# A change to a kernel

A Trainium2 kernel in Tile for eight cores. Each change is traced through the code before it is run; then its result is given, and at the end why.

## The inputs

From the reference program:

~~~python
D_MODEL = 1024
BATCH = 1
SEQ = 1024
DEPTH = 1
GRID_W = 64
CTX_LEN = 256
FOURIER_WIDTH = D_MODEL // 2
FOURIER_GROUPS = 4
FOURIER_GROUP_DIM = FOURIER_WIDTH // FOURIER_GROUPS
LRU_WIDTH = D_MODEL
LRU_HEADS = 8
LRU_HEAD_DIM = LRU_WIDTH // LRU_HEADS
LRU_CONV_W = 4
LRU_C = 8.0
N_DIR = 2
D_FF = 2816
N_MOD = 6
RMS_EPS = 1e-6
IN_WIDTH = FOURIER_WIDTH + 2 * LRU_WIDTH + 2 * D_MODEL
kernel_name = "fourier_rglru_convffn_hybrid_dit"
_drawn_inputs = setup_float32
def setup_float32(seed: int = 0) -> dict:
    key = jax.random.key(0)
    ks = jax.random.split(key, 24)
    f32 = jnp.float32
    L, D, R, F = DEPTH, D_MODEL, LRU_WIDTH, FOURIER_WIDTH
    def nrm(k, shape, scale):
        return jax.random.normal(k, shape, f32) * scale
    a_target = jax.random.uniform(ks[12], (L, N_DIR, R), f32, 0.9, 0.999)
    sig = a_target ** (1.0 / LRU_C)
    lru_lambda = jnp.log(sig) - jnp.log1p(-sig)
    return {
        "x": nrm(ks[0], (BATCH, SEQ, D), 1.0),
        "c": nrm(ks[1], (BATCH, D), 1.0),
        "ctx": nrm(ks[2], (BATCH, CTX_LEN, D), 1.0),
        "c_ctx": nrm(ks[3], (D,), 1.0),
        "mod_w": nrm(ks[4], (L, D, N_MOD * D), 0.5 * D ** -0.5),
        "mod_b": nrm(ks[5], (L, N_MOD * D), 0.02),
        "norm1_g": 1.0 + nrm(ks[6], (L, D), 0.02),
        "norm2_g": 1.0 + nrm(ks[7], (L, D), 0.02),
        "w_in": nrm(ks[8], (L, D, IN_WIDTH), D ** -0.5),
        "lru_conv_w": nrm(ks[9], (L, LRU_CONV_W, R), LRU_CONV_W ** -0.5),
        "lru_conv_b": nrm(ks[10], (L, R), 0.02),
        "lru_ga_w": nrm(ks[11], (L, N_DIR, LRU_HEADS, LRU_HEAD_DIM, LRU_HEAD_DIM), LRU_HEAD_DIM ** -0.5),
        "lru_ga_b": nrm(ks[13], (L, N_DIR, R), 0.02),
        "lru_gx_w": nrm(ks[14], (L, N_DIR, LRU_HEADS, LRU_HEAD_DIM, LRU_HEAD_DIM), LRU_HEAD_DIM ** -0.5),
        "lru_gx_b": nrm(ks[15], (L, N_DIR, R), 0.02),
        "lru_lambda": lru_lambda,
        "w_fourier": nrm(ks[16], (L, F, D), F ** -0.5),
        "w_lru_out": nrm(ks[17], (L, R, D), R ** -0.5),
        "w_o": nrm(ks[18], (L, D, D), D ** -0.5),
        "ffn_w_up": nrm(ks[19], (L, D, 2 * D_FF), D ** -0.5),
        "ffn_conv_w": nrm(ks[20], (L, 3, 3, 2 * D_FF), 1.0 / 3.0),
        "ffn_conv_b": nrm(ks[21], (L, 2 * D_FF), 0.02),
        "ffn_w_down": nrm(ks[22], (L, D_FF, D), D_FF ** -0.5),
        "final_g": 1.0 + nrm(ks[23], (D,), 0.02),
    }
def setup_float32(seed=0):
    import zlib
    import numpy as np
    out = dict(_drawn_inputs(seed))
    spreads = {}
    factors = {'ctx': 2.944,
     'norm1_g': 6.526,
     'norm2_g': 8.0,
     'lru_ga_b': 8.0,
     'lru_gx_b': 8.0,
     'ffn_conv_b': 8.0,
     'final_g': 2.915}
    for name, (base, spread) in spreads.items():
        noise = np.random.default_rng([zlib.crc32(name.encode()), seed]).standard_normal(out[name].shape)
        drawn = base * np.exp(spread * noise) if base else spread * noise
        out[name] = __import__('jax').numpy.asarray(drawn.astype(out[name].dtype))
    for name, factor in factors.items():
        out[name] = (out[name] * factor).astype(out[name].dtype)
    return out
def setup_inputs():
    return {k: jnp.asarray(v).astype(jnp.bfloat16) for k, v in setup_float32(0).items()}
~~~

## The kernel

This version passes the check below. Lines that stand in the diff are not repeated here, as marked.

~~~python
import numpy as np
import concourse.bass as bass
from concourse import mybir
bf = mybir.dt.bfloat16
f32 = mybir.dt.float32
ACT = mybir.ActivationFunctionType
ALU = mybir.AluOpType
AX = mybir.AxisListType
M3 = ("core_a", "core_b", "hbm")
G8 = [list(range(8))]
EPS = 1e-6
def input_shard_spec():
    return {
        "c": (None, M3),
        "c_ctx": (M3,),
        "mod_w": (None, M3, None),
        "lru_conv_w": (None, None, M3),
        "lru_conv_b": (None, M3),
        "lru_ga_w": (None, None, M3, None, None),
        "lru_gx_w": (None, None, M3, None, None),
        "lru_ga_b": (None, None, M3),
        "lru_gx_b": (None, None, M3),
# ... lines 23 to 34 stand in the diff
    cd = np.cos(ang) / np.sqrt(128.0)
    sd = np.sin(ang) / np.sqrt(128.0)
    ch = np.stack([np.concatenate([cd[:, 64 * h:64 * h + 64], sd[:, 64 * h:64 * h + 64]], 1) for h in range(2)], 0)
    ident = np.eye(128)
    i64 = np.concatenate([np.eye(64), np.eye(64)], 0)
    sgn = np.where(np.arange(128) % 2 == 0, 1.0, -1.0)[:, None]
    misc = np.concatenate([ident, i64, sgn, np.ones((128, 1))], 1)
    b16 = mybir.dt.np(bf) if hasattr(mybir.dt, "np") else None
    if b16 is None:
        import ml_dtypes
        b16 = ml_dtypes.bfloat16
    return [np.ascontiguousarray(a).astype(b16) for a in (tok.reshape(128, -1), ch, misc)]
def kernel(tc, ins, outs):
    nc = tc.nc
    out = outs[0]
    tok_np, ch_np, misc_np = _tables()
    tok_d = nc.inline_tensor(tok_np, name="toktab")
    ch_d = nc.inline_tensor(ch_np, name="chtab")
# ... lines 53 to 66 stand in the diff
        def big(dt=f32):
# ... lines 68 to 177 stand in the diff
        V.tensor_copy(pAT[:], pA[:, 0:24])
# ... lines 179 to 232 stand in the diff
        for t in range(4):
            V.tensor_scalar(cwd[:, t, :], ident, pBT[:, 24 + t:25 + t], None, ALU.mult)
        hb_ = T([128, 4], f32, "hb_")
        V.tensor_scalar(hb_[:], pBT[:, 29:33], 0.5, None, ALU.mult)
        spt = T([128, 6], f32, "spt")
        S.activation(spt[:, 0:2], pBT[:, 33:35], ACT.Abs)
        S.activation(spt[:, 0:2], spt[:, 0:2], ACT.Exp, scale=-1.0)
        S.activation(spt[:, 0:2], spt[:, 0:2], ACT.Ln, bias=1.0)
        V.tensor_scalar(spt[:, 2:4], pBT[:, 33:35], -1.0, 0.0, ALU.mult, ALU.max)
        V.tensor_tensor(spt[:, 0:2], spt[:, 0:2], spt[:, 2:4], ALU.add)
        k4 = T([128, 2], f32, "k4")
        k8 = T([128, 2], f32, "k8")
        V.tensor_scalar(k4[:], spt[:, 0:2], -4.0, None, ALU.mult)
        V.tensor_scalar(k8[:], spt[:, 0:2], -8.0, None, ALU.mult)
        zc = T([128, 259], bf, "zc")
        zx = T([128, 1027], bf, "zx")
        for t_ in (zc, zx):
            n_ = t_.shape[1]
            GP.memset(t_[:, 0:2], 0.0)
# ... lines 252 to 263 stand in the diff
            PE.matmul(pcc[:, 0:256], lhsT=cwd[:, t, :], rhs=zc[:, t:t + 256], start=(t == 0), stop=(t == 3))
        S.activation(u[:, 0:256], pcc[:, 0:256], ACT.Identity, bias=pBT[:, 28:29])
        V.tensor_copy(u[:, 1280:1536], u[:, 0:256])
        pu = big()
        for h in range(2):
            for t in range(4):
                PE.matmul(pu[:, 512 * h:512 * h + 512], lhsT=cwd[:, t, :], rhs=zx[:, 512 * h + t:512 * h + t + 512], start=(t == 0), stop=(t == 3))
            if h == 0:
                S.activation(u[:, 256:768], pu[:, 0:512], ACT.Identity, bias=pBT[:, 28:29])
            else:
                V.tensor_scalar(u[:, 768:1280], pu[:, 512:1024], pBT[:, 28:29], None, ALU.add)
        tr_, ti_ = [], []
        for d in range(2):
            base = 0 if d == 0 else 256
            lat0 = 256 if d == 0 else 0
            ctx0 = 0 if d == 0 else 1024
            for wname, wt, lst, bi in (("r", ga, tr_, d), ("i", gx, ti_, 2 + d)):
                pg = big()
                pg2 = sm()
                PE.matmul(pg2[:, 0:256], lhsT=wt[:, d, :], rhs=u[:, 0:256], start=True, stop=True)
                for h in range(2):
                    PE.matmul(pg[:, 512 * h:512 * h + 512], lhsT=wt[:, d, :], rhs=u[:, 256 + 512 * h:768 + 512 * h], start=True, stop=True)
                tt = T([128, 1280], f32 if wname == "r" else bf, f"t{wname}{d}")
                S.activation(tt[:, ctx0:ctx0 + 256], pg2[:, 0:256], ACT.Tanh, scale=0.5, bias=hb_[:, bi:bi + 1])
                S.activation(tt[:, lat0:lat0 + 1024], pg[:], ACT.Tanh, scale=0.5, bias=hb_[:, bi:bi + 1])
                lst.append(tt)
        aa, bb, hh = [], [], []
        for d in range(2):
            a_ = tr_[d]
            m_ = T([128, 1280], f32, f"m{d}")
            S.activation(m_[:], tr_[d][:], ACT.Exp, scale=k8[:, d:d + 1], bias=k8[:, d:d + 1])
            S.activation(a_[:], tr_[d][:], ACT.Exp, scale=k4[:, d:d + 1], bias=k4[:, d:d + 1])
            V.tensor_scalar(m_[:], m_[:], 1.0, -1e-12, ALU.subtract, ALU.min)
            aa.append((a_, m_))
        for d in range(2):
            a_, m_ = aa[d]
            v_ = ti_[d]
            V.scalar_tensor_tensor(v_[:], ti_[d][:], 1.0, u[:, 256 * d:256 * d + 1280], ALU.add, ALU.mult)
            q_ = T([128, 1280], bf, f"q{d}")
            S.activation(q_[:], m_[:], ACT.Sqrt, scale=-0.25)
            V.tensor_tensor(q_[:], q_[:], v_[:], ALU.mult)
            h_ = q_
            if d == 0:
                V.tensor_tensor_scan(h_[:], a_[:], q_[:], 0.0, ALU.mult, ALU.add)
            else:
                V.tensor_tensor_scan(h_[:, ::-1], a_[:, ::-1], q_[:, ::-1], 0.0, ALU.mult, ALU.add)
            hh.append(h_)
        RT = T([128, 1024], bf, "RT")
        V.tensor_tensor(RT[:], hh[0][:, 256:1280], hh[1][:, 0:1024], ALU.add)
        pf = big()
# ... lines 314 to 374 stand in the diff
            for h in range(2):
                PE.matmul(pgb[:, 512 * h:512 * h + 512], lhsT=ones8[:], rhs=pay3a[:, 1024 * q + 512 * h:1024 * q + 512 * h + 512], start=True, stop=True)
            S.activation(gb[:, 1024 * q:1024 * q + 1024], pgb[:], ACT.Copy, scale=0.5 if q == 0 else 1.0)
        mt2 = T([128, 16], f32, "mt2")
        V.tensor_reduce(mt2[:], pay2a[:].rearrange("p r c -> p c r"), axis=AX.X, op=ALU.add)
        V.tensor_tensor(mt2[:], mt2[:], pBT[:, 8:24], ALU.add)
        A2 = T([128, 8], f32, "A2")
        V.scalar_tensor_tensor(A2[:], mt2[:, 8:16], 1.0, pBT[:, 0:8], ALU.add, ALU.mult)
        cvd = T([128, 2, 9, 3, 64], bf, "cvd")
        for gv in range(2):
            for t in range(9):
                for i in range(3):
                    col = (35 + 18 * gv + 2 * t + i) if i < 2 else (71 + 9 * gv + t)
                    GP.tensor_scalar(cvd[:, gv, t, i, :], i64, pBT[:, col:col + 1], 1.0, ALU.mult, ALU.mult)
        ups = []
        for i in range(3):
            up = T([128, 2, 18, 66], bf, f"ups{i}")
            for gv in range(2):
                GP.memset(up[:, gv, 0:18:17, :], 0.0)
                GP.memset(up[:, gv, 1:17, 0:66:65], 0.0)
            ups.append(up)
        wdv = ins["ffn_w_down"][0].rearrange("(r n) d -> n r d", n=352)
        wd = []
        def load_wd(i):
            w_ = T([128, 8, 1024], bf, f"wd{i}")
# ... lines 400 to 406 stand in the diff
        mT = T([128, 1024], bf, "mT")
        m2T = T([128, 1024], bf, "m2T")
        pft = big()
# ... lines 410 to 421 stand in the diff
        st2 = T([128, 8], f32, "st2")
        for h in range(2):
            hs = slice(512 * h, 512 * h + 512)
            for k in range(8):
                PE.matmul(po[:, hs], lhsT=mT[:, 128 * k:128 * k + 128], rhs=wo[:, k, hs], start=(k == 0), stop=(k == 7))
            V.tensor_tensor(x1[:, hs], po[:, hs], gb[:, hs], ALU.mult)
# ... lines 428 to 435 stand in the diff
        h2T = T([128, 2, 8, 64], bf, "h2T")
        for k in range(8):
# ... lines 438 to 450 stand in the diff
                for c in range(2):
                    for k in range(8):
                        PE.matmul(pu_[:, 512 * c:512 * c + 512], lhsT=wup[:, k, gv, 128 * i:128 * i + 128],
                                  rhs=h2a[c][:, :, 64 * k:64 * k + 64], start=(k == 0), stop=(k == 7))
                    o = ups[i][:, gv, 1 + 8 * c:9 + 8 * c, 1:65]
                    iv = pu_[:, 512 * c:512 * c + 512].rearrange("p (y x) -> p y x", x=64)
                    if c == 0:
                        S.copy(o, iv)
                    else:
                        V.tensor_copy(o, iv)
            pcv = []
            for gv in range(2):
                pq = big()
                up = ups[i][:, gv]
                for t in range(9):
                    dy, dx = t // 3, t % 3
                    for r in range(2):
                        for c in range(2):
                            PE.matmul(pq[64 * c:64 * c + 64, 512 * r:512 * r + 512],
                                      lhsT=cvd[64 * r:64 * r + 64, gv, t, i, :],
                                      rhs=up[64 * r:64 * r + 64, 8 * c + dy:8 * c + dy + 8, dx:dx + 64],
                                      start=(t == 0), stop=(t == 8))
                pcv.append(pq)
            gl = T([128, 2, 512], bf, f"gl{i}")
            for r in range(2):
                cg = 89 + 2 * i + r
# ... lines 477 to 484 stand in the diff
                for h in range(2):
                    PE.matmul(pd[:, 512 * h:512 * h + 512], lhsT=Gall[:, i, R].rearrange("p c f -> p (c f)"), rhs=wd[i][:, R, 512 * h:512 * h + 512],
                              start=(i == 0 and R == 0), stop=(i == 2 and R == 7))
        for h in range(2):
            hs = slice(512 * h, 512 * h + 512)
            t2 = T([128, 512], f32, f"t2{h}")
            V.tensor_tensor(t2[:], pd[:, hs], gb[:, 1024 + 512 * h:1536 + 512 * h], ALU.mult)
# ... lines 492 to 503 stand in the diff
~~~

## The check

Each version is built for the chip and then run in the instruction-level simulator with its race detector on. The run must end, and the outputs must be finite and agree with the reference within bounds. A version can fail by a data race, a semaphore race, a deadlock, NaN or inf, wrong values, a read of memory that it has not written, or a refusal by the build. The simulator fills memory that was never written with NaN and refuses most reads of bytes that still belong to an earlier tile. Tile gives a tile its slot at its first write; tiles of one tag take their slots in the order in which the code first writes them, while other ready work may be reordered; a deadlock over slots is found when the kernel is built.

## Change 1, to the kernel above

~~~diff
--- before.py
+++ after.py
@@ -23,12 +23,13 @@
         "lru_lambda": (None, None, M3),
     }
 def _tables():
-    t = np.arange(1024)[:, None].astype(np.float64)
+    t = np.arange(512)[:, None].astype(np.float64)
     n = np.arange(512)[None, :].astype(np.float64)
     ang = 2 * np.pi * ((t * n) % 1024) / 1024
     cn = np.cos(ang) / 32.0
     sn = -np.sin(ang) / 32.0
-    tok = np.stack([cn, sn], 0).reshape(2, 8, 128, 512).transpose(2, 1, 0, 3)
+    sn[0, :] = np.where(np.arange(512) % 2 == 0, 1.0, -1.0) / 32.0
+    tok = np.stack([cn, sn], 0).reshape(2, 4, 128, 512).transpose(2, 1, 0, 3)
     d = np.arange(128)[:, None].astype(np.float64)
     k = np.arange(128)[None, :].astype(np.float64)
     ang = 2 * np.pi * ((d * k) % 128) / 128
@@ -53,14 +54,15 @@
     misc_d = nc.inline_tensor(misc_np, name="misctab")
     pid = nc.sync.partition_id()
     from contextlib import ExitStack
+    es2 = ExitStack()
     with ExitStack() as es:
         P = es.enter_context(tc.sbuf_pool(name="main", bufs=1))
         PS = es.enter_context(tc.psum_pool(name="ps", bufs=3))
         PS1 = es.enter_context(tc.psum_pool(name="ps1", bufs=2))
-        SH = {"xs": "S1", "wr": "S1", "fall": "S1", "hT": "S2", "wd0": "S2", "toks": "S3", "wd1": "S3", "wo": "S4", "wd2": "S4",
+        SH = {"wr": "S1", "fall": "S1", "hTa": "S2", "wd0": "S2", "wd1": "S3", "wo": "S4", "wd2": "S4",
               "mw2": "H0", "h2a0": "H0", "wf": "H1", "h2a1": "H1", "ups0": "F0", "tr0": "F0", "ups1": "F1", "tr1": "F1",
               "ups2": "F2", "m0": "F2", "m1": "F3", "x1": "F3", "win": "W", "Gall": "W", "pay3": "M1", "mw1": "M1", "ctx": "C", "V2": "C",
-              "hcT": "C2", "pay3a": "C2", "gl0": "tg3", "gl1": "tg4", "gl2": "gy", "t20": "zx", "t21": "u", "fin": "q0", "mT": "ti0", "m2T": "ti1",
+              "gl0": "tg3", "gl1": "tg4", "gl2": "gy", "t20": "zx", "t21": "u", "fin": "q0", "mT": "ti0", "m2T": "ti1",
               "xn2": "q0", "h2T": "q1", "Rall": "U"}
         def T(shape, dt, name):
             return P.tile(shape, dt, name=name, tag=SH.get(name, name))
@@ -68,110 +70,146 @@
             return PS.tile([128, 1024] if dt == f32 else [128, 2048], dt, name="big", tag="big")
         def sm(dt=f32):
             return PS1.tile([128, 512] if dt == f32 else [128, 1024], dt, name="sm", tag="sm")
-        def ld(o, i, eng=None):
-            (eng or nc.sync).dma_start(out=o, in_=i)
+        DI = mybir.DependencyInfo(mybir.DependencyClass.Sync, mybir.DependencyReason.DATA)
+        V, S, PE, GP = nc.vector, nc.scalar, nc.tensor, nc.gpsimd
+        bulk = []
+        def gate(inst, on):
+            tc.add_manual_dep(inst.ins, on.ins.name, DI, reason="gate")
+        def ld(o, i, eng=None, after=None, lag=0):
+            d = (eng or nc.sync).dma_start(out=o, in_=i)
+            if after is not None:
+                gate(d, after)
+            if lag:
+                if len(bulk) >= lag:
+                    gate(d, bulk[-lag])
+                bulk.append(d)
+            return d
         misc = T([128, 194], bf, "misc")
         cs = T([128, 2], bf, "cs")
         mw1 = T([128, 2048], bf, "mw1")
-        mw2 = T([128, 4096], bf, "mw2")
         xown = T([128, 1024], bf, "xown")
         parA = T([24, 128], bf, "parA")
         parB = T([101, 128], bf, "parB")
         ctx = T([128, 2, 1024], bf, "ctx")
-        xs = T([128, 8, 1024], bf, "xs")
         win = T([128, 8, 5, 128], bf, "win")
         ga = T([128, 2, 128], bf, "ga")
         gx = T([128, 2, 128], bf, "gx")
         chs = T([128, 128], bf, "chs")
-        toks = T([128, 8, 2, 512], bf, "toks")
+        toks = T([128, 4, 2, 512], bf, "toks")
+        epst = T([128, 1], f32, "epst")
+        V.memset(epst[:], EPS)
+        nh = T([128, 2], f32, "nh")
+        V.memset(nh[:], -0.5)
+        S.activation(nh[:, 1:2], epst[:], ACT.Tanh)
+        V.memset(parB[:], 0.0)
+        ones8 = T([9, 128], bf, "ones8")
+        V.memset(ones8[:], 1.0)
+        neg5 = T([128, 2], f32, "neg5")
+        V.memset(neg5[:], -0.5)
+        A = nc.scalar
+        xin = ins["x"][0]
+        ld(xown[0:64, :], xin[bass.ds(pid * 64, 64), :])
+        ld(xown[64:128, :], xin[bass.ds(pid * 64 + 512, 64), :])
+        ld(cs[:, 0:1], ins["c"][:].rearrange("a p -> p a"), A)
+        ld(cs[:, 1:2], ins["c_ctx"][:].unsqueeze(1), A)
+        ld(mw1[:], ins["mod_w"][0, :, 0:2048], A)
+        ld(misc[:], misc_d[:], A)
+        ld(parA[0:8, :], ins["norm1_g"][:].rearrange("a (k p) -> (a k) p", p=128), A)
+        ld(parA[8:24, :], ins["mod_b"][0:1, 0:2048].rearrange("a (k p) -> (a k) p", p=128), A)
+        w_in = ins["w_in"][0].rearrange("(k p) n -> p k n", p=128)
+        ld(ctx[:], ins["ctx"][0].rearrange("(t p) d -> p t d", p=128))
+        ld(win[:, :, 0, :], w_in[:, :, bass.ds(pid * 128 + 512, 128)])
+        ld(win[:, :, 1, :], w_in[:, :, bass.ds(pid // 2 * 128, 128)])
+        ident = misc[:, 0:128]
+        i64 = misc[:, 128:192]
+        sT = T([128, 2], bf, "sT")
+        th = T([128, 2], f32, "th")
+        S.activation(th[:], cs[:], ACT.Tanh, scale=0.5)
+        V.tensor_scalar(th[:], th[:], 0.5, 0.5, ALU.mult, ALU.add)
+        V.tensor_tensor(sT[:], th[:], cs[:], ALU.mult)
+        pay1 = T([128, 32], f32, "pay1")
+        pay1a = T([128, 8, 32], f32, "pay1a")
+        hTa = T([128, 2, 8, 512], bf, "hTa")
+        pm = sm()
+        for j in range(16):
+            PE.matmul(pm[:, 2 * j:2 * j + 2], lhsT=mw1[:, 128 * j:128 * j + 128], rhs=sT[:], start=True, stop=True)
+        V.tensor_copy(pay1[:], pm[:, 0:32])
+        junk = T([128, 1024], bf, "junk")
+        st = T([128, 4], f32, "st")
+        def rstd(o, ssum, n):
+            V.tensor_scalar(ssum, ssum, 1.0 / 1024, EPS, ALU.mult, ALU.add)
+            GP.tensor_tensor(o, ssum, neg5[:, 0:n], ALU.pow)
+        S.activation(junk[:], xown[:], ACT.Square, accum_out=st[:, 0:1])
+        rstd(st[:, 1:2], st[:, 0:1], 1)
+        xn = T([128, 1024], bf, "xn2")
+        V.tensor_scalar(xn[:], xown[:], st[:, 1:2], None, ALU.mult)
+        xT = sm(bf)
+        xnT = T([128, 1024], bf, "h2T")
+        for kk in range(2):
+            for k in range(4 * kk, 4 * kk + 4):
+                PE.transpose(xT[:, 128 * k:128 * k + 128], xn[:, 128 * k:128 * k + 128], ident)
+            V.tensor_copy(xnT[:, 512 * kk:512 * kk + 512], xT[:, 512 * kk:512 * kk + 512])
+        with tc.collective(replica_groups=G8, shared_outs=[pay1a[:], hTa[:]], sems=3) as cc:
+            incs = [cc.remote_dma_broadcast_einops(pay1a[:], pay1[:], remote_sem=cc.sems[0], repeat="R p f -> S p R f")]
+            for kk in range(2):
+                incs.append(cc.remote_dma_broadcast_einops(hTa[:, kk], xnT[:, 512 * kk:512 * kk + 512], remote_sem=cc.sems[1 + kk], repeat="R p f -> S p R f"))
+            trigA = cc.last_trigger
+            cc.wait_inc(cc.sems[0], incs[0], acquire=[pay1a[:]])
+            for kk in range(2):
+                cc.wait_inc(cc.sems[1 + kk], incs[1 + kk], acquire=[hTa[:, kk]])
+        mw2 = T([128, 4096], bf, "mw2")
         wf = T([128, 4, 1024], bf, "wf")
+        wr = T([128, 8, 1024], bf, "wr")
         wo = T([128, 8, 1024], bf, "wo")
         wup = T([128, 8, 2, 384], bf, "wup")
         fgb = T([128, 1024], bf, "fgb")
-        nc.gpsimd.memset(wup[:, :, :, 352:384], 0.0)
-        nc.vector.memset(parB[:], 0.0)
-        A = nc.scalar
-        ld(cs[:, 0:1], ins["c"][:].rearrange("a p -> p a"))
-        ld(cs[:, 1:2], ins["c_ctx"][:].unsqueeze(1), A)
-        ld(mw1[:], ins["mod_w"][0, :, 0:2048])
-        ld(misc[:], misc_d[:], A)
-        xin = ins["x"][0]
-        for c in range(2):
-            ld(xown[64 * c:64 * c + 64, :], xin[bass.ds(pid * 64 + 512 * c, 64), :])
-        ld(parA[0:8, :], ins["norm1_g"][:].rearrange("a (k p) -> (a k) p", p=128), A)
-        ld(parA[8:24, :], ins["mod_b"][0:1, 0:2048].rearrange("a (k p) -> (a k) p", p=128), A)
-        w_in = ins["w_in"][0].rearrange("(k p) n -> p k n", p=128)
-        ld(ctx[:], ins["ctx"][0].rearrange("(t p) d -> p t d", p=128), A)
-        xv = xin.rearrange("(c r f) d -> c f r d", c=2, r=8)
-        for g in range(2):
-            for c in range(2):
-                ld(xs[64 * c:64 * c + 64, 4 * g:4 * g + 4, :], xv[c, :, 4 * g:4 * g + 4, :])
-        ld(win[:, :, 0, :], w_in[:, :, bass.ds(pid * 128 + 512, 128)])
-        ld(parB[0:8, :], ins["norm2_g"][:].rearrange("a (k p) -> (a k) p", p=128), A)
-        ld(parB[8:24, :], ins["mod_b"][0:1, 3072:5120].rearrange("a (k p) -> (a k) p", p=128), A)
-        ld(parB[24:28, :], ins["lru_conv_w"][0], A)
-        ld(parB[28:29, :], ins["lru_conv_b"][:], A)
-        ld(parB[29:31, :], ins["lru_ga_b"][0], A)
-        ld(parB[31:33, :], ins["lru_gx_b"][0], A)
-        ld(parB[33:35, :], ins["lru_lambda"][0], A)
-        ld(ga[:], ins["lru_ga_w"][0, :, 0].rearrange("d i j -> i d j"), A)
-        ld(gx[:], ins["lru_gx_w"][0, :, 0].rearrange("d i j -> i d j"), A)
-        ld(win[:, :, 1, :], w_in[:, :, bass.ds(pid // 2 * 128, 128)])
-        ld(chs[:], ch_d[bass.ds(pid % 2, 1)].rearrange("o p c -> (o p) c"))
-        ld(toks[:], tok_d[:].rearrange("p (j s n) -> p j s n", j=8, s=2))
-        ld(win[:, :, 2, :], w_in[:, :, bass.ds(pid * 128 + 1536, 128)])
-        ld(win[:, :, 3, :], w_in[:, :, bass.ds(pid * 128 + 2560, 128)])
-        ld(win[:, :, 4, :], w_in[:, :, bass.ds(pid * 128 + 3584, 128)])
-        ld(mw2[:], ins["mod_w"][0, :, 2048:6144])
+        pay3a = T([9, 2048], bf, "pay3a")
+        GP.memset(wup[:, :, :, 352:384], 0.0)
+        ld(parB[24:28, :], ins["lru_conv_w"][0], after=trigA)
+        ld(parB[28:29, :], ins["lru_conv_b"][:])
+        ld(parB[29:31, :], ins["lru_ga_b"][0])
+        ld(parB[31:33, :], ins["lru_gx_b"][0])
+        ld(parB[33:35, :], ins["lru_lambda"][0])
+        ld(ga[:], ins["lru_ga_w"][0, :, 0].rearrange("d i j -> i d j"))
+        ld(gx[:], ins["lru_gx_w"][0, :, 0].rearrange("d i j -> i d j"))
+        ld(parB[0:8, :], ins["norm2_g"][:].rearrange("a (k p) -> (a k) p", p=128))
+        ld(parB[8:24, :], ins["mod_b"][0:1, 3072:5120].rearrange("a (k p) -> (a k) p", p=128))
         cw = ins["ffn_conv_w"][0].rearrange("a b n -> (a b) n")
         cb = ins["ffn_conv_b"][:]
         for gv in range(2):
             o = 2816 * gv
-            ld(parB[35 + 18 * gv:53 + 18 * gv, :].rearrange("(t i) p -> t i p", i=2) if False else parB[35 + 18 * gv:53 + 18 * gv, :],
+            ld(parB[35 + 18 * gv:53 + 18 * gv, :],
                cw[:, bass.ds(pid * 352 + o, 256)].rearrange("t (i p) -> t i p", p=128))
             ld(parB[71 + 9 * gv:80 + 9 * gv, 0:96], cw[:, bass.ds(pid * 352 + o + 256, 96)])
             for dup in range(2):
                 ld(parB[89 + 6 * gv:94 + 6 * gv, 64 * dup:64 * dup + 64],
                    cb[:, bass.ds(pid * 352 + o, 320)].rearrange("a (i p) -> (a i) p", p=64))
                 ld(parB[94 + 6 * gv:95 + 6 * gv, 64 * dup:64 * dup + 32], cb[:, bass.ds(pid * 352 + o + 320, 32)])
+        LAG = 4
+        ld(win[:, :, 2, :], w_in[:, :, bass.ds(pid * 128 + 1536, 128)], lag=LAG)
+        ld(chs[:], ch_d[bass.ds(pid % 2, 1)].rearrange("o p c -> (o p) c"))
+        tkv = tok_d[:].rearrange("p (j s n) -> p j s n", j=4, s=2)
+        for j in range(0, 4, 2):
+            ld(toks[:, j:j + 2], tkv[:, j:j + 2], lag=LAG)
+        ld(win[:, :, 4, :], w_in[:, :, bass.ds(pid * 128 + 3584, 128)], lag=LAG)
+        ld(win[:, :, 3, :], w_in[:, :, bass.ds(pid * 128 + 2560, 128)], lag=LAG)
+        for q in range(4):
+            ld(mw2[:, 1024 * q:1024 * q + 1024], ins["mod_w"][0, :, 2048 + 1024 * q:3072 + 1024 * q], lag=LAG)
+        ld(pay3a[8:9, 0:1024], ins["mod_b"][0:1, 2048:3072])
+        ld(pay3a[8:9, 1024:2048], ins["mod_b"][0:1, 5120:6144])
         for a in range(4):
-            ld(wf[:, a, :], ins["w_fourier"][0].rearrange("(r a q) d -> a r q d", a=4, q=16)[a])
-        ld(wo[:], ins["w_o"][0].rearrange("(k p) d -> p k d", p=128))
+            ld(wf[:, a, :], ins["w_fourier"][0].rearrange("(r a q) d -> a r q d", a=4, q=16)[a], lag=LAG)
+        wrv = ins["w_lru_out"][0].rearrange("(k p) d -> p k d", p=128)
+        wov = ins["w_o"][0].rearrange("(k p) d -> p k d", p=128)
+        for k in range(8):
+            ld(wr[:, k, :], wrv[:, k, :], lag=LAG)
+        for k in range(8):
+            ld(wo[:, k, :], wov[:, k, :], lag=LAG)
+        ld(fgb[:], ins["final_g"][:].partition_broadcast(128))
         wu = ins["ffn_w_up"][0].rearrange("(k p) n -> p k n", p=128)
         for gv in range(2):
-            ld(wup[:, :, gv, 0:352], wu[:, :, bass.ds(pid * 352 + 2816 * gv, 352)])
-        ld(fgb[:], ins["final_g"][:].partition_broadcast(128))
-        ident = misc[:, 0:128]
-        i64 = misc[:, 128:192]
-        V, S, PE, GP = nc.vector, nc.scalar, nc.tensor, nc.gpsimd
-        epst = T([128, 1], f32, "epst")
-        V.memset(epst[:], EPS)
-        ones8 = T([9, 128], bf, "ones8")
-        V.memset(ones8[:], 1.0)
-        sT = T([128, 2], bf, "sT")
-        th = T([128, 2], f32, "th")
-        S.activation(th[:], cs[:], ACT.Tanh, scale=0.5)
-        V.tensor_scalar(th[:], th[:], 0.5, 0.5, ALU.mult, ALU.add)
-        V.tensor_tensor(sT[:], th[:], cs[:], ALU.mult)
-        pay1 = T([128, 33], f32, "pay1")
-        pay1a = T([128, 8, 33], f32, "pay1a")
-        pm = sm()
-        for j in range(16):
-            PE.matmul(pm[:, 2 * j:2 * j + 2], lhsT=mw1[:, 128 * j:128 * j + 128], rhs=sT[:], start=True, stop=True)
-        V.tensor_copy(pay1[:, 0:32], pm[:, 0:32])
-        junk = T([128, 1024], bf, "junk")
-        st = T([128, 4], f32, "st")
-        S.activation(junk[:], xown[:], ACT.Square, accum_out=st[:, 0:1])
-        S.activation(st[:, 1:2], st[:, 0:1], ACT.Sqrt, scale=1.0 / 1024, bias=epst[:])
-        V.reciprocal(pay1[:, 32:33], st[:, 1:2])
-        def coll(o, i, inc_kw):
-            with tc.collective(replica_groups=G8, shared_outs=[o] if not isinstance(o, tuple) else [o[1]], sems=1) as cc:
-                (recv,) = cc.sems
-                oo = o[0] if isinstance(o, tuple) else o
-                acq = o[1] if isinstance(o, tuple) else o
-                inc = cc.remote_dma_broadcast_einops(oo, i, remote_sem=recv, **inc_kw)
-                cc.wait_inc(recv, inc, acquire=[acq])
-        coll(pay1a[:], pay1[:], dict(repeat="R p f -> S p R f"))
+            for k in range(0, 8, 4):
+                ld(wup[:, k:k + 4, gv, 0:352], wu[:, k:k + 4, bass.ds(pid * 352 + 2816 * gv, 352)], lag=LAG)
         pA = sm(bf)
         PE.transpose(pA[:, 0:24], parA[:], ident[0:24, 0:24])
         pAT = T([128, 24], f32, "pAT")
@@ -179,54 +217,59 @@
         stc = T([128, 8], f32, "stc")
         for t in range(2):
             S.activation(junk[:], ctx[:, t, :], ACT.Square, accum_out=stc[:, t:t + 1])
-        S.activation(stc[:, 2:4], stc[:, 0:2], ACT.Sqrt, scale=1.0 / 1024, bias=epst[:])
-        V.reciprocal(stc[:, 4:6], stc[:, 2:4])
+        rstd(stc[:, 2:4], stc[:, 0:2], 2)
         for t in range(2):
-            V.tensor_scalar(ctx[:, t, :], ctx[:, t, :], stc[:, 4 + t:5 + t], None, ALU.mult)
+            V.tensor_scalar(ctx[:, t, :], ctx[:, t, :], stc[:, 2 + t:3 + t], None, ALU.mult)
         cT = big(bf)
+        hcT = T([128, 8, 256], bf, "hcT")
         for k in range(8):
             for t in range(2):
                 PE.transpose(cT[:, k * 256 + t * 128:k * 256 + t * 128 + 128], ctx[:, t, 128 * k:128 * k + 128], ident)
+        V.tensor_copy(hcT[:, 0:4].rearrange("p k t -> p (k t)"), cT[:, 0:1024])
+        S.copy(hcT[:, 4:8].rearrange("p k t -> p (k t)"), cT[:, 1024:2048])
         mt = T([128, 16, 2], f32, "mt")
-        V.tensor_reduce(mt[:].rearrange("p j s -> p (j s)"), pay1a[:, :, 0:32].rearrange("p r c -> p c r"), axis=AX.X, op=ALU.add)
+        V.tensor_reduce(mt[:].rearrange("p j s -> p (j s)"), pay1a[:].rearrange("p r c -> p c r"), axis=AX.X, op=ALU.add)
         V.tensor_tensor(mt[:], mt[:], pAT[:, 8:24].unsqueeze(2).broadcast_to([128, 16, 2]), ALU.add)
         Am = T([128, 8, 2], f32, "Am")
         V.scalar_tensor_tensor(Am[:], mt[:, 8:16, :], 1.0, pAT[:, 0:8].unsqueeze(2).broadcast_to([128, 8, 2]), ALU.add, ALU.mult)
-        hcT = T([128, 8, 256], bf, "hcT")
-        hT = T([128, 8, 1024], bf, "hT")
+        shb = T([128, 8, 2], bf, "shb")
+        V.tensor_copy(shb[:], mt[:, 0:8, :])
+        wz = T([128, 2, 8, 128], bf, "wz")
+        zb = T([128, 5, 2], f32, "zb")
+        zbh = T([128, 5, 2], f32, "zbh")
+        for k in range(8):
+            for q in range(2):
+                V.tensor_scalar(wz[:, q, k, :], win[:, k, 0, :], Am[:, k, q:q + 1], None, ALU.mult)
+        def biases(ws):
+            pb = sm()
+            for w in ws:
+                for k in range(8):
+                    PE.matmul(pb[:, 2 * w:2 * w + 2], lhsT=win[:, k, w, :], rhs=shb[:, k, :], start=(k == 0), stop=(k == 7))
+            w0, w1 = ws[0], ws[-1] + 1
+            V.tensor_copy(zb[:, w0:w1].rearrange("p w q -> p (w q)"), pb[:, 2 * w0:2 * w1])
+            V.tensor_scalar(zbh[:, w0:w1], zb[:, w0:w1], 0.5, None, ALU.mult)
+            w0 = max(w0, 1)
+            for k in range(8):
+                V.tensor_scalar(win[:, k, w0:w1, :], win[:, k, w0:w1, :], Am[:, k, 0:1], None, ALU.mult)
+        biases([0, 1])
         def affine(eng, o, i, sc, b):
             if eng == 0:
                 V.tensor_scalar(o, i, sc, b, ALU.mult, ALU.add)
             else:
                 S.activation(o, i, ACT.Identity, scale=sc, bias=b)
-        for k in range(8):
-            affine(k % 2, hcT[:, k, :], cT[:, k * 256:k * 256 + 256], Am[:, k, 1:2], mt[:, k, 1:2])
-        for g in range(2):
-            for r in range(4 * g, 4 * g + 4):
-                V.tensor_scalar(xs[:, r, :], xs[:, r, :], pay1a[:, r, 32:33], None, ALU.mult)
+        def proj(w, ps):
             for kk in range(2):
-                xT = big(bf)
-                for k in range(4 * kk, 4 * kk + 4):
-                    for r in range(4):
-                        off = (k % 4) * 512 + r * 128
-                        PE.transpose(xT[:, off:off + 128], xs[:, 4 * g + r, 128 * k:128 * k + 128], ident)
-                for k in range(4 * kk, 4 * kk + 4):
-                    o = hT[:, k, :].rearrange("p (c r f) -> p r c f", c=2, r=8)[:, 4 * g:4 * g + 4]
-                    i = xT[:, (k % 4) * 512:(k % 4) * 512 + 512].rearrange("p (r c f) -> p r c f", r=4, c=2)
-                    affine(k % 2, o, i, Am[:, k, 0:1], mt[:, k, 0:1])
-        wr = T([128, 8, 1024], bf, "wr")
-        ld(wr[:], ins["w_lru_out"][0].rearrange("(k p) d -> p k d", p=128))
-        def proj(w, ps):
-            for g in range(2):
-                for k in range(8):
-                    rhs = hT[:, k, :].rearrange("p (c q) -> p c q", c=2)[:, :, 256 * g:256 * g + 256]
-                    PE.matmul(ps[:, 512 * g:512 * g + 512], lhsT=win[:, k, w, :], rhs=rhs, start=(k == 0), stop=(k == 7))
+                for g in range(2):
+                    for k in range(4 * kk, 4 * kk + 4):
+                        lw = wz[:, 0, k, :] if w == 0 else win[:, k, w, :]
+                        PE.matmul(ps[:, 512 * g:512 * g + 512], lhsT=lw, rhs=hTa[:, kk, 4 * g:4 * g + 4, 128 * (k % 4):128 * (k % 4) + 128],
+                                  start=(k == 0), stop=(k == 7))
         def nat(ps, g):
-            return ps[:, 512 * g:512 * g + 512].rearrange("p (c q) -> p c q", c=2)
+            return ps[:, 512 * g:512 * g + 512].rearrange("p (r c f) -> p r c f", c=2, f=64)
         def natv(t, g):
-            return t.rearrange("p (c q) -> p c q", c=2)[:, :, 256 * g:256 * g + 256]
+            return t.rearrange("p (c r f) -> p r c f", c=2, f=64)[:, 4 * g:4 * g + 4]
         pB = sm(bf)
-        PE.transpose(pB[:, 0:101 + 1][:, 0:101], parB[:], ident[0:101, 0:101])
+        PE.transpose(pB[:, 0:101], parB[:], ident[0:101, 0:101])
         pBT = T([128, 101], f32, "pBT")
         V.tensor_copy(pBT[:], pB[:, 0:101])
         cwd = T([128, 4, 128], bf, "cwd")
@@ -252,12 +295,15 @@
             GP.memset(t_[:, n_ - 1:n_], 0.0)
         pc = sm()
         for k in range(8):
-            PE.matmul(pc[:, 0:256], lhsT=win[:, k, 0, :], rhs=hcT[:, k, :], start=(k == 0), stop=(k == 7))
-        S.activation(zc[:, 2:258], pc[:, 0:256], ACT.Copy)
+            PE.matmul(pc[:, 0:256], lhsT=wz[:, 1, k, :], rhs=hcT[:, k, :], start=(k == 0), stop=(k == 7))
+        S.activation(zc[:, 2:258], pc[:, 0:256], ACT.Identity, bias=zb[:, 0, 1:2])
         pz = big()
         proj(0, pz)
         for g in range(2):
-            (S.copy if g == 0 else V.tensor_copy)(natv(zx[:, 2:1026], g), nat(pz, g))
+            if g == 0:
+                S.activation(natv(zx[:, 2:1026], g), nat(pz, g), ACT.Identity, bias=zb[:, 0, 0:1])
+            else:
+                V.tensor_scalar(natv(zx[:, 2:1026], g), nat(pz, g), zb[:, 0, 0:1], None, ALU.add)
         u = T([128, 1536], bf, "u")
         pcc = sm()
         for t in range(4):
@@ -314,61 +360,79 @@
         proj(1, pf)
         U = T([128, 1024], bf, "U")
         for g in range(2):
-            S.copy(natv(U[:], g), nat(pf, g))
-        pv = big()
-        for j in range(8):
-            PE.matmul(pv[:, 128 * j:128 * j + 128], lhsT=U[:, 128 * j:128 * j + 128], rhs=chs[:], start=True, stop=True)
-        V2 = T([128, 16, 4, 2, 16], bf, "V2")
+            S.activation(natv(U[:], g), nat(pf, g), ACT.Identity, bias=zb[:, 1, 0:1])
+        EO = T([128, 2, 512], bf, "EO")
+        z512 = T([128, 128], bf, "z512")
+        GP.memset(z512[:], 0.0)
+        GP.memset(EO[:, 1, 0:1], 0.0)
+        V.tensor_copy(z512[:, 0:1], U[:, 512:513])
+        V.tensor_copy(EO[:, 0, 0:1], U[:, 0:1])
+        V.tensor_tensor(EO[:, 0, 1:512], U[:, 1:512], U[:, 1023:512:-1], ALU.add)
+        V.tensor_tensor(EO[:, 1, 1:512], U[:, 1:512], U[:, 1023:512:-1], ALU.subtract)
+        biases([2, 3, 4])
+        pv = sm()
+        for j in range(4):
+            for s_ in range(2):
+                o = 64 * (2 * j + s_)
+                PE.matmul(pv[:, o:o + 64], lhsT=EO[:, s_, 128 * j:128 * j + 128], rhs=chs[:, 64 * s_:64 * s_ + 64], start=True, stop=not (j == 0 and s_ == 1))
+                if j == 0 and s_ == 1:
+                    PE.matmul(pv[:, o:o + 64], lhsT=z512[:], rhs=chs[:, 0:64], start=False, stop=True)
+        V2 = T([128, 8, 4, 2, 16], bf, "V2")
         pvv = pv[:].rearrange("p (js a q) -> p js a q", a=4, q=16)
         sgnf = T([128, 1], f32, "sgnf")
         V.tensor_copy(sgnf[:], misc[:, 192:193])
         S.copy(V2[:, :, :, 0, :], pvv)
         V.tensor_scalar(V2[:, :, :, 1, :], pvv, sgnf[:], None, ALU.mult)
         py = sm()
-        for j in range(8):
-            for s in range(2):
-                PE.matmul(py[:], lhsT=V2[:, 2 * j + s].rearrange("p a c q -> p (a c q)"), rhs=toks[:, j, s, :],
-                          start=(j == 0 and s == 0), stop=(j == 7 and s == 1))
+        for j in range(4):
+            for s_ in range(2):
+                PE.matmul(py[:], lhsT=V2[:, 2 * j + s_].rearrange("p a c q -> p (a c q)"), rhs=toks[:, j, s_, :],
+                          start=(j == 0 and s_ == 0), stop=(j == 3 and s_ == 1))
         YT = T([128, 512], bf, "YT")
         S.copy(YT[:], py[:])
         Yall = T([128, 4, 2, 64], bf, "Yall")
-        coll((Yall[:].rearrange("(r q) a c f -> r q (a c) f", q=16) if False else Yall[:].rearrange("p a c f -> p (a c) f"), Yall[:]),
-             YT[:], dict(rearrange="R (ac q) (S f) -> S (R q) ac f", sizes=dict(q=16, f=64)))
-        tgall = []
-        for w in (3, 4):
-            pg = big()
-            proj(w, pg)
-            tg = T([128, 1024], bf, f"tg{w}")
-            for g in range(2):
-                S.activation(natv(tg[:], g), nat(pg, g), ACT.Tanh, scale=0.5)
-            ta = T([128, 8, 2, 64], bf, f"tga{w}")
-            coll(ta[:], tg[:].rearrange("p (c s f) -> p c s f", c=2, s=8), dict(rearrange="R p c S f -> S p R c f"))
-            tgall.append(ta)
-        py2 = big()
-        proj(2, py2)
-        gy = T([128, 1024], bf, "gy")
-        for g in range(2):
-            S.activation(natv(gy[:], g), nat(py2, g), ACT.Gelu_apprx_tanh)
-        V.tensor_tensor(RT[:], RT[:], gy[:], ALU.mult)
-        Rall = T([128, 8, 2, 64], bf, "Rall")
-        coll(Rall[:], RT[:].rearrange("p (c s f) -> p c s f", c=2, s=8), dict(rearrange="R p c S f -> S p R c f"))
+        Rall = T([128, 8, 128], bf, "Rall")
+        tga = [T([128, 8, 128], bf, f"tga{w}") for w in (3, 4)]
         pay2 = T([128, 16], f32, "pay2")
         pay2a = T([128, 8, 16], f32, "pay2a")
+        pay3 = T([1, 2048], bf, "pay3")
+        ccB = es2.enter_context(tc.collective(replica_groups=G8, shared_outs=[Yall[:], Rall[:], tga[0][:], tga[1][:], pay2a[:], pay3a[0:8]], sems=6))
+        nB = [0]
+        def sendB(o, acq, i, kw):
+            sem = ccB.sems[nB[0]]
+            nB[0] += 1
+            inc = ccB.remote_dma_broadcast_einops(o, i, remote_sem=sem, **kw)
+            ccB.wait_inc(sem, inc, acquire=[acq])
         pm2 = sm()
         for j in range(16):
             PE.matmul(pm2[:, j:j + 1], lhsT=mw2[:, 1024 + 128 * j:1152 + 128 * j], rhs=sT[:, 0:1], start=True, stop=True)
         V.tensor_copy(pay2[:], pm2[:, 0:16])
-        coll(pay2a[:], pay2[:], dict(repeat="R p f -> S p R f"))
-        pay3 = T([1, 2048], bf, "pay3")
-        pay3a = T([9, 2048], bf, "pay3a")
-        ld(pay3a[8:9, 0:1024], ins["mod_b"][0:1, 2048:3072])
-        ld(pay3a[8:9, 1024:2048], ins["mod_b"][0:1, 5120:6144])
+        sendB(pay2a[:], pay2a[:], pay2[:], dict(repeat="R p f -> S p R f"))
         for q in range(4):
             pr = sm()
             off = (0 if q < 2 else 3072) + 512 * (q % 2)
             PE.matmul(pr[0:1, :], lhsT=sT[:, 0:1], rhs=mw2[:, off:off + 512], start=True, stop=True)
             S.copy(pay3[:, 512 * q:512 * q + 512], pr[0:1, :])
-        coll(pay3a[0:8], pay3[:], dict(repeat="R p f -> S (R p) f"))
+        sendB(pay3a[0:8], pay3a[0:8], pay3[:], dict(repeat="R p f -> S (R p) f"))
+        sendB(Yall[:].rearrange("p a c f -> p (a c) f"), Yall[:], YT[:], dict(rearrange="R (ac q) (S f) -> S (R q) ac f", sizes=dict(q=16, f=64)))
+        py2 = big()
+        proj(2, py2)
+        gy = T([128, 1024], bf, "gy")
+        for g in range(2):
+            gs = slice(512 * g, 512 * g + 512)
+            S.activation(gy[:, gs], py2[:, gs], ACT.Gelu_apprx_tanh, bias=zb[:, 2, 0:1])
+        RTs = T([128, 8, 2, 64], bf, "RTs")
+        V.tensor_tensor(RTs[:], RT[:].rearrange("p (c r f) -> p r c f", c=2, f=64), gy[:].rearrange("p (r c f) -> p r c f", c=2, f=64), ALU.mult)
+        for w in (4, 3):
+            pg = big()
+            proj(w, pg)
+            tg = T([128, 8, 128], bf, f"tg{w}")
+            for g in range(2):
+                S.activation(tg[:, 4 * g:4 * g + 4].rearrange("p r t -> p (r t)"), pg[:, 512 * g:512 * g + 512], ACT.Tanh, scale=0.5, bias=zbh[:, w, 0:1])
+            sendB(tga[w - 3][:], tga[w - 3][:], tg[:], dict(rearrange="R p S f -> S p R f"))
+            if w == 4:
+                sendB(Rall[:], Rall[:], RTs[:].rearrange("p s c f -> p s (c f)"), dict(rearrange="R p S f -> S p R f"))
+        es2.close()
         gb = T([128, 2048], bf, "gb")
         for q in range(2):
             pgb = big()
@@ -400,7 +464,8 @@
             n = 128 if i < 2 else 96
             if i == 2:
                 GP.memset(w_[96:128], 0.0)
-            ld(w_[0:n], wdv[128 * i:128 * i + n])
+            for r in range(0, 8):
+                ld(w_[0:n, r], wdv[128 * i:128 * i + n, r], lag=LAG)
             wd.append(w_)
         load_wd(0)
         load_wd(1)
@@ -410,12 +475,12 @@
         for D in range(8):
             for a in range(4):
                 PE.matmul(pft[:, 128 * D:128 * D + 128], lhsT=wf[:, a, 128 * D:128 * D + 128], rhs=Yall[:, a].rearrange("p c f -> p (c f)"), start=(a == 0), stop=(a == 3))
-        V.scalar_tensor_tensor(mT[:], tgall[0][:].rearrange("p r c f -> p (r c f)"), 1.0, pft[:], ALU.add, ALU.mult)
+        V.scalar_tensor_tensor(mT[:], tga[0][:].rearrange("p r t -> p (r t)"), 1.0, pft[:], ALU.add, ALU.mult)
         prt = big()
         for D in range(8):
             for k in range(8):
-                PE.matmul(prt[:, 128 * D:128 * D + 128], lhsT=wr[:, k, 128 * D:128 * D + 128], rhs=Rall[:, k].rearrange("p c f -> p (c f)"), start=(k == 0), stop=(k == 7))
-        V.scalar_tensor_tensor(m2T[:], tgall[1][:].rearrange("p r c f -> p (r c f)"), 1.0, prt[:], ALU.add, ALU.mult)
+                PE.matmul(prt[:, 128 * D:128 * D + 128], lhsT=wr[:, k, 128 * D:128 * D + 128], rhs=Rall[:, k], start=(k == 0), stop=(k == 7))
+        V.scalar_tensor_tensor(m2T[:], tga[1][:].rearrange("p r t -> p (r t)"), 1.0, prt[:], ALU.add, ALU.mult)
         V.tensor_tensor(mT[:], mT[:], m2T[:], ALU.add)
         po = big()
         x1 = T([128, 1024], f32, "x1")
@@ -428,8 +493,7 @@
             V.tensor_tensor(x1[:, hs], x1[:, hs], xown[:, hs], ALU.add)
             S.activation(junk[:, hs], x1[:, hs], ACT.Square, accum_out=st2[:, h:h + 1])
         V.tensor_tensor(st2[:, 2:3], st2[:, 0:1], st2[:, 1:2], ALU.add)
-        S.activation(st2[:, 3:4], st2[:, 2:3], ACT.Sqrt, scale=1.0 / 1024, bias=epst[:])
-        V.reciprocal(st2[:, 4:5], st2[:, 3:4])
+        rstd(st2[:, 4:5], st2[:, 2:3], 1)
         xn2 = T([128, 1024], bf, "xn2")
         V.tensor_scalar(xn2[:], x1[:], st2[:, 4:5], None, ALU.mult)
         pT2 = sm(bf)
@@ -438,13 +502,13 @@
             PE.transpose(pT2[:, 128 * k:128 * k + 128], xn2[:, 128 * k:128 * k + 128], ident)
             affine(k % 2, h2T[:, :, k, :], pT2[:, 128 * k:128 * k + 128].rearrange("p (c f) -> p c f", c=2), A2[:, k:k + 1], mt2[:, k:k + 1])
         load_wd(2)
-        h2a = []
-        for c in range(2):
-            ha = T([128, 8, 512], bf, f"h2a{c}")
-            coll(ha[:], h2T[:, c].rearrange("p k f -> p (k f)"), dict(repeat="R p f -> S p R f"))
-            h2a.append(ha)
+        h2a = [T([128, 8, 512], bf, f"h2a{c}") for c in range(2)]
+        with tc.collective(replica_groups=G8, shared_outs=[h2a[0][:], h2a[1][:]], sems=2) as cc:
+            incs = [cc.remote_dma_broadcast_einops(h2a[c][:], h2T[:, c].rearrange("p k f -> p (k f)"), remote_sem=cc.sems[c], repeat="R p f -> S p R f") for c in range(2)]
+            for c in range(2):
+                cc.wait_inc(cc.sems[c], incs[c], acquire=[h2a[c][:]])
         Gall = T([128, 3, 8, 2, 64], bf, "Gall")
-        pss = []
+        ccD = es2.enter_context(tc.collective(replica_groups=G8, shared_outs=[Gall[:]], sems=6))
         for i in range(3):
             for gv in range(2):
                 pu_ = big()
@@ -477,8 +541,11 @@
                 cv = 95 + 2 * i + r
                 S.activation(gl[:, r, :], pcv[0][:, 512 * r:512 * r + 512], ACT.Gelu_apprx_tanh, bias=pBT[:, cg:cg + 1])
                 V.scalar_tensor_tensor(gl[:, r, :], pcv[1][:, 512 * r:512 * r + 512], pBT[:, cv:cv + 1], gl[:, r, :], ALU.add, ALU.mult)
-                coll((Gall[64 * r:64 * r + 64, i].rearrange("p r c f -> p r (c f)"), Gall[64 * r:64 * r + 64, i]),
-                     gl[:, r, :], dict(rearrange="R (c p) (S f) -> S p R (c f)", sizes=dict(c=2, f=64)))
+                sem = ccD.sems[2 * i + r]
+                inc = ccD.remote_dma_broadcast_einops(Gall[64 * r:64 * r + 64, i].rearrange("p r c f -> p r (c f)"), gl[:, r, :], remote_sem=sem,
+                                                      rearrange="R (c p) (S f) -> S p R (c f)", sizes=dict(c=2, f=64))
+                ccD.wait_inc(sem, inc, acquire=[Gall[64 * r:64 * r + 64, i]])
+        es2.close()
         pd = big()
         for i in range(3):
             for R in range(8):
@@ -492,12 +559,13 @@
             V.tensor_tensor(x1[:, hs], x1[:, hs], t2[:], ALU.add)
             S.activation(junk[:, hs], x1[:, hs], ACT.Square, accum_out=st2[:, 5 + h:6 + h])
         V.tensor_tensor(st2[:, 2:3], st2[:, 5:6], st2[:, 6:7], ALU.add)
-        S.activation(st2[:, 3:4], st2[:, 2:3], ACT.Sqrt, scale=1.0 / 1024, bias=epst[:])
-        V.reciprocal(st2[:, 4:5], st2[:, 3:4])
+        rstd(st2[:, 4:5], st2[:, 2:3], 1)
         fin = T([128, 1024], bf, "fin")
         V.scalar_tensor_tensor(fin[:], x1[:], st2[:, 4:5], fgb[:], ALU.mult, ALU.mult)
         fall = T([128, 8, 1024], bf, "fall")
-        coll(fall[:], fin[:], dict(repeat="R p f -> S p R f"))
+        with tc.collective(replica_groups=G8, shared_outs=[fall[:]], sems=1) as cc:
+            inc = cc.remote_dma_broadcast_einops(fall[:], fin[:], remote_sem=cc.sems[0], repeat="R p f -> S p R f")
+            cc.wait_inc(cc.sems[0], inc, acquire=[fall[:]])
         ov = out[0].rearrange("(c r f) d -> c f r d", c=2, r=8)
         for c in range(2):
             (nc.sync if c == 0 else nc.scalar).dma_start(out=ov[c], in_=fall[64 * c:64 * c + 64])
~~~

### Trace

1. Hunks in order.
 - `_tables`: t falls to 512, `sn[0,:]` is rewritten, tok is (128, 4·2·512).
 - `SH`: tags of xs, toks, hcT and pay3a are dropped; hTa joins S2.
 - Loads: `gate`, `lag`, LAG=4, moved before or after collective A.
 - Collective A: pay1a and hTa, three semaphores.
 - `rstd` by `pow`, new `wz`, `zb`, `zbh`, `biases`.
 - `proj`, `nat`, `natv` take the hTa layout.
 - Fourier fold: EO, z512, V2 of 8 groups.
 - Collective B with six semaphores through `es2`, RTs.
 - `load_wd` split by r; h2a in one collective; ccD with six semaphores; fall.

2. Is the token order kept by `proj`? A rank's xown holds rows pid·64 and pid·64+512, so column 64c+f of each transpose is token 512c+64R+f. The send puts 512 columns per kk at hTa[:, kk, R]. For g=0, k=0 the rhs is hTa[:,0,0:4,0:128], N=512. For k=5 it is hTa[:,1,…,128:256]. For g=1, k=7 it is ranks 4 to 7, columns 384:512. Output columns are (r c f). `nat` reads them so, and `natv` selects `[:, 4 * g:4 * g + 4]` of (c r f). The order agrees.

3. Does interleaving g inside kk break accumulation? Group g=0 stays open while g=1 starts. The groups occupy columns 0:512 and 512:1024 f32, two different 2 KiB banks. The Trainium skill (PSUM page) has a start clear only the bits of its own bank and quadrants, so both sums survive.

4. `biases([0, 1])` writes pb columns 0:2 and 2:4, each over k=0..7 before the next start, then copies 0:4. It scales only win 1, since `w0 = max(w0, 1)`; win 0 is replaced by wz. `biases([2, 3, 4])` uses columns 4:10 and copies 4:10. It stands after proj(1) and before proj(2), so the weights are read raw for the bias and scaled for the projection. The in-place writes depend on the matmul reads under Tile. zbh halves the bias for `scale=0.5`; correct for tanh.

5. The context: hcT is plain transposed, normalised ctx; `wz[:, 1]` and `zb[:, 0, 1:2]` carry c_ctx. The pads of zc stay the GP zeros, because the bias goes only into 2:258.

6. Fold: `U[:, 1023:512:-1]` has 511 elements, 1023 to 513, matching `1:512`. For t=1 the partner is 1023, for t=511 it is 513. Token 0 goes to EO[:,0,0]; EO[:,1,0] is zero. Token 512 is z512 column 0, added with the cosine half into group j=0, s=1, where `sn[0]` is (-1)^n/32. Could the sign trick for n+512 fail? Partition parity equals t parity, 1024-t has the same parity, and 512 is even like slot 0. It holds. The second matmul with `start=False` follows its own start directly in one bank, so it adds. V2's 8·4·16 equals pv's 512 columns.

7. New operands: `GP.tensor_tensor(o, ssum, neg5[:, 0:n], ALU.pow)` has SBUF operands only, so GpSimd's lack of a PSUM port is not touched. neg5 is set by memset before. Whether the build accepts pow there the Trainium skill does not say. The values are positive.

8. Semaphores: collective B takes indices 0 to 5 in the order pay2a, pay3a, Yall, tga[1], Rall, tga[0]; that is six of `sems=6`. ccD uses 2i+r, 0 to 5. Each send precedes its own wait in every rank, so no rank waits on a send hidden behind that same wait. Collective A takes three for three sends. Closing es2 twice is legal, as its stack is emptied and refilled.

9. Slots: Rall takes tag U after EO and z512 read U. xn, q0, xn2 and fin follow one another in tag q0; xnT, q1, h2T in q1. wd0 takes S2 after the last proj. V2 takes C after ctx is transposed. The LAG gates point only to earlier DMAs (`bulk[-lag]`), so they add no backward edge. pay3a row 8 is loaded apart from rows 0:8. No slot cycle appears in the printed lines.

10. Space: toks no longer shares with wd1, hcT no longer with pay3a, and wz, EO, RTs are new. Does the main pool still fit? Per partition, one slot per tag at its largest tile, padded to 32 bytes:
 - S1, S2, S3, S4 at 16384: 65536.
 - H0, H1: 16384. wup: 12288. W: 10240. toks: 8192. Running 112640.
 - F0 to F3 at 5120: 20480. cvd: 6912. Running 140032.
 - M1, C, hcT, wz, pay3a, gb at 4096: 24576. Running 164608.
 - 2048 each: xown, junk, fgb, RT, U, EO, gy, RTs, tga3, tga4, tg3, tg4: 24576. Running 189184.
 - ti0, ti1, q0, q1 at 2560: 10240. u 3072, zx 2080, zc 544: 5696. Running 205120.
 - cwd, YT, Yall, pay1a at 1024: 4096. ga, gx, pay2a at 512: 1536. Running 210752.
 - parA, parB, chs, ones8, z512 at 256: 1280. misc and pBT at 416: 832. Running 212864.
 - pay1 128, mt 128, pAT 96, Am, zb, zbh, pay2, mt2 at 64 (320): 672. Running 213536.
 - cs, epst, nh, neg5, sT, th, st, stc, shb, hb_, spt, k4, k8, sgnf, A2, st2 at 32: 512. Total 214048.

11. The Trainium skill (SBUF page) gives 224 KiB active less 16 KiB descriptor scratch, about 208 KiB, or 212992 bytes. The total is 1056 bytes above. Could padding explain it? Dropping the padding saves about 400 bytes, still some 600 above. Could the short tiles pay3a or ones8 be cheaper? An allocation reserves its bytes on all 128 partitions. The same sum before the change is about 20.9 KB smaller, near 193150, and fitted. The left-out lines can only add tiles.

12. Does anything else free room? All tags sit in one pool `main` with `bufs=1`, open until the end, so no tag's region returns. PSUM is 3·2+2·1 = 8 banks, exactly full and unchanged.

13. Weighing: data layout, fold, accumulation groups and semaphore counts close. The one excess is space, met at build on every schedule. It is about 0.5 % over a limit stated as approximate, so a pass stays quite possible if the scratch is smaller here. The forecast is that the build refuses the kernel for lack of SBUF.

Verdict before the run: the build refuses it (chance of passing: 46 in 100).

### Result

The version was refused by the build.

~~~text
ValueError: Not enough space for pool "main" with 209.03125 kb per partition, max_allocated=0 in MemoryType.SB. There was 207.8740234375 kb per partition left
Pool allocated at kernel.py:67
~~~

## Trying a fix

Steps 10 and 11 found this: their 214048 bytes are exactly the message's 209.03125 kb for pool "main"; the limit is its 207.8740234375 kb left. EO moves to tag q0, dead between the `RT` sum and `xn2`, returning 2048 bytes where about 1185 are needed.

~~~diff
--- before.py
+++ after.py
@@ -64,5 +64,5 @@
               "ups2": "F2", "m0": "F2", "m1": "F3", "x1": "F3", "win": "W", "Gall": "W", "pay3": "M1", "mw1": "M1", "ctx": "C", "V2": "C",
               "gl0": "tg3", "gl1": "tg4", "gl2": "gy", "t20": "zx", "t21": "u", "fin": "q0", "mT": "ti0", "m2T": "ti1",
-              "xn2": "q0", "h2T": "q1", "Rall": "U"}
+              "xn2": "q0", "h2T": "q1", "Rall": "U", "EO": "q0"}
         def T(shape, dt, name):
             return P.tile(shape, dt, name=name, tag=SH.get(name, name))
~~~

The total falls to 212000 bytes, 207.03125 kb, below the limit. EO needs 2048 of q0's 2560 bytes. Its first write waits for the `RT` addition, which stands earlier and needs nothing from EO; the pv matmuls release it before xn2, so no slot cycle arises. The remaining risk is a second fault that the refusal hid: `ALU.pow` on GpSimd, the six-semaphore collectives, the gates or the folded numerics. Chance of passing: 77 in 100.

The patched version passed the check.

The run confirms that the pool now fits and shows no second fault in the simulator; the patched version was not run on a chip. The patch cures the fault for the check and keeps every part of the change. It gives up an overlap: EO's first write now waits for the `RT` addition's read of q0. Returning `toks` to S3 with `wd1` would also free enough, but no run tested that.

## Why change 1 failed

With `bufs=1` each tag keeps one slot as large as its largest tile, and the pool is refused when those slots together exceed what is left per partition. The build's message gives the limit, and its total for the pool matches this count of one slot per tag. Before the change, `SH` protected these lines: `toks` shared S3 with `wd1`, and `hcT` shared C2 with `pay3a`. That kernel needed 193152 bytes. The lost sharing and the new tags add 20960, the smaller `pay1` and `pay1a` take back 64, and the net rise is 20896.

On a chip. The build refuses this version, so no program exists and nothing reaches a chip.

The trace in hindsight. Steps 10 and 12 decided it: the slot total is right to the byte, and no tag's region returns before the end. Step 11 compared that total with 212992 bytes, but the build had only about 212863 left, so its excess of 1056 and its "still some 600 above" are too low; less the roughly 400 bytes of padding, nearly 800 remain. The exact match settles the doubt about left-out lines, which add nothing to this total, and the refusal answers step 13's doubt over the approximate limit. Whether the build takes `pow` on GpSimd, left open in step 7, is answered by the patched version, which keeps it and passed.

To carry over. When a change adds or enlarges tiles or drops entries from a tag-sharing map in a `bufs=1` pool, add up every tag's largest tile in bytes, padded to 32, and compare it with slightly less than 208 KiB per partition, since here 207.874 KiB was left.
